# Retention output stage: the two heads of a pair issued side by side, each with its own PSUM bank

A Trainium2 kernel in Tile, reviewed for correctness before it was run.

## The reference

~~~python
import jax, jax.numpy as jnp
from jax import lax
import numpy as np
D_MODEL = 1024
BATCH = 1
SEQ = 1024
DEPTH = 2
GRID_W = 64
CTX_LEN = 256
D_MIX = D_MODEL
D_RET = D_MIX // 2
D_RWKV = D_MIX - D_RET
HEAD_DIM = 64
N_RET_HEADS = D_RET // HEAD_DIM
N_RWKV_HEADS = D_RWKV // HEAD_DIM
RET_CHUNK = 128
LORA_W = 64
LORA_A = 64
SHIFT_K = 3
D_SHIFT = 3 * D_RWKV + LORA_W + LORA_A
D_IN = 4 * D_RET + D_SHIFT + D_RWKV
ROPE_BASE = 10000.0
NORM_EPS = 1e-6
RWKV_GN_EPS = 64e-5
IN_SPLITS = [D_RET, 2 * D_RET, 3 * D_RET, 4 * D_RET, 4 * D_RET + D_SHIFT]
RWKV_SPLITS = [D_RWKV, 2 * D_RWKV, 3 * D_RWKV, 3 * D_RWKV + LORA_W]
kernel_name = 'hymba_retention_rwkv7_prefix_dit'
def rms_norm(x, w):
    xf = x.astype(jnp.float32)
    return xf * lax.rsqrt(jnp.mean(xf * xf, axis=-1, keepdims=True) + NORM_EPS) * w
def adaln(cond, w_mod, b_mod):
    m = jax.nn.silu(cond.astype(jnp.float32)) @ w_mod + b_mod
    return jnp.split(m, 3, axis=-1)
def to_heads(t, n_heads):
    b, l, _ = t.shape
    return t.astype(jnp.float32).reshape(b, l, n_heads, HEAD_DIM).transpose(0, 2, 1, 3)
def rope_1d(xh, pos):
    nf = xh.shape[-1] // 2
    inv = ROPE_BASE ** (-jnp.arange(nf, dtype=jnp.float32) / nf)
    ang = pos[:, None] * inv[None, :]
    cos, sin = jnp.cos(ang), jnp.sin(ang)
    x1, x2 = xh[..., :nf], xh[..., nf:]
    return jnp.concatenate([x1 * cos - x2 * sin, x1 * sin + x2 * cos], axis=-1)
def rope_2d(x, row_pos, col_pos):
    half = x.shape[-1] // 2
    return jnp.concatenate([rope_1d(x[..., :half], row_pos), rope_1d(x[..., half:], col_pos)], axis=-1)
def retention_scan(q, k, v, log_gamma, s0):
    b, h, l, dh = q.shape
    n_chunks = l // RET_CHUNK
    to_chunks = lambda t: t.reshape(b, h, n_chunks, RET_CHUNK, dh).transpose(2, 0, 1, 3, 4)
    lg = log_gamma.astype(jnp.float32)[:, None]
    idx = jnp.arange(RET_CHUNK, dtype=jnp.float32)
    rel = idx[:, None] - idx[None, :]
    decay_mask = jnp.where(rel >= 0, jnp.exp(lg[:, :, None] * jnp.maximum(rel, 0.0)), 0.0)
    q_decay = jnp.exp(lg * (idx + 1.0))[:, :, None]
    k_decay = jnp.exp(lg * (RET_CHUNK - 1.0 - idx))[:, :, None]
    chunk_decay = jnp.exp(lg * RET_CHUNK)[:, :, None]
    def step(s, qkv):
        qc, kc, vc = qkv
        scores = jnp.einsum('bhid,bhjd->bhij', qc, kc) * decay_mask
        inner = jnp.einsum('bhij,bhjd->bhid', scores, vc)
        cross = jnp.einsum('bhid,bhde->bhie', qc * q_decay, s)
        s_new = s * chunk_decay + jnp.einsum('bhjd,bhje->bhde', kc * k_decay, vc)
        return s_new, inner + cross
    s_fin, o = lax.scan(step, s0, (to_chunks(q), to_chunks(k), to_chunks(v)))
    return o.transpose(1, 2, 0, 3, 4).reshape(b, h, l, dh), s_fin
def head_norm_merge(o, norm_w):
    o = o * lax.rsqrt(jnp.mean(o * o, axis=-1, keepdims=True) + NORM_EPS)
    b, h, l, dh = o.shape
    return o.transpose(0, 2, 1, 3).reshape(b, l, h * dh) * norm_w
def retention_branch(ql, kl, vl, qc, kc, vc, row_pos, col_pos, log_gamma, norm_w):
    hd = lambda t: to_heads(t, N_RET_HEADS)
    scale = HEAD_DIM ** -0.5
    ql = rope_2d(hd(ql), row_pos, col_pos)
    kl = rope_2d(hd(kl), row_pos, col_pos) * scale
    vl = hd(vl)
    qc, kc, vc = hd(qc), hd(kc) * scale, hd(vc)
    s0 = jnp.zeros((ql.shape[0], N_RET_HEADS, HEAD_DIM, HEAD_DIM), jnp.float32)
    fl = lambda t: jnp.flip(t, axis=2)
    oc_f, sc_f = retention_scan(qc, kc, vc, log_gamma[0], s0)
    ol_f, _ = retention_scan(ql, kl, vl, log_gamma[0], sc_f)
    oc_b, sc_b = retention_scan(fl(qc), fl(kc), fl(vc), log_gamma[1], s0)
    ol_b, _ = retention_scan(fl(ql), fl(kl), fl(vl), log_gamma[1], sc_b)
    out_l = head_norm_merge(ol_f + fl(ol_b), norm_w)
    out_c = head_norm_merge(oc_f + fl(oc_b), norm_w)
    return out_l, out_c
def centred_conv(x, w):
    k_size = w.shape[0]
    pad = k_size // 2
    l = x.shape[1]
    xp = jnp.pad(x, ((0, 0), (pad, pad), (0, 0)))
    return sum(xp[:, i:i + l] * w[i] for i in range(k_size))
def rwkv7_scan(r, w, k, v, kap, a, s0, reverse):
    xs = tuple(jnp.swapaxes(t, 0, 1) for t in (r, w, k, v, kap, a))
    def step(s, inp):
        r_t, w_t, k_t, v_t, kap_t, a_t = inp
        s_kap = jnp.einsum('bhvk,bhk->bhv', s, kap_t)
        s = (s * w_t[:, :, None, :]
             - s_kap[..., None] * (kap_t * a_t)[:, :, None, :]
             + v_t[..., None] * k_t[:, :, None, :])
        return s, jnp.einsum('bhvk,bhk->bhv', s, r_t)
    s_fin, y = lax.scan(step, s0, xs, reverse=reverse)
    return jnp.swapaxes(y, 0, 1), s_fin
def rwkv_branch(pl, pc, shift_w, w0, w2, a0, a2, k_k, k_a, r_k, ln_w, ln_b):
    def features(p):
        h = centred_conv(p.astype(jnp.float32), shift_w)
        r, k, v, xw, xa = jnp.split(h, RWKV_SPLITS, axis=-1)
        b, l, _ = r.shape
        hs = lambda t: t.reshape(b, l, N_RWKV_HEADS, HEAD_DIM)
        kk = hs(k * k_k)
        kk = kk / jnp.maximum(jnp.sqrt(jnp.sum(kk * kk, axis=-1, keepdims=True)), 1e-12)
        dirs = []
        for d in range(2):
            w_log = -jax.nn.softplus(-(w0[d] + jnp.tanh(xw) @ w2[d])) - 0.5
            decay = jnp.exp(-jnp.exp(w_log))
            a = jax.nn.sigmoid(a0[d] + xa @ a2[d])
            k_mod = k * (1.0 + (a - 1.0) * k_a)
            dirs.append((hs(r), hs(decay), hs(k_mod), hs(v), kk, hs(a)))
        bonus = jnp.sum(hs(r) * hs(k) * r_k, axis=-1, keepdims=True) * hs(v)
        return dirs, bonus
    def readout(y, bonus):
        mu = jnp.mean(y, axis=-1, keepdims=True)
        var = jnp.mean(jnp.square(y - mu), axis=-1, keepdims=True)
        y = (y - mu) * lax.rsqrt(var + RWKV_GN_EPS) * ln_w.reshape(N_RWKV_HEADS, HEAD_DIM) \
            + ln_b.reshape(N_RWKV_HEADS, HEAD_DIM) + bonus
        b, l = y.shape[:2]
        return y.reshape(b, l, D_RWKV)
    dirs_c, bonus_c = features(pc)
    dirs_l, bonus_l = features(pl)
    s0 = jnp.zeros((pl.shape[0], N_RWKV_HEADS, HEAD_DIM, HEAD_DIM), jnp.float32)
    y_c, y_l = 0.0, 0.0
    for d in range(2):
        rev = d == 1
        yc, sc = rwkv7_scan(*dirs_c[d], s0, rev)
        yl, _ = rwkv7_scan(*dirs_l[d], sc, rev)
        y_c = y_c + yc
        y_l = y_l + yl
    return readout(y_l, bonus_l), readout(y_c, bonus_c)
def setup_inputs(seed: int = 0) -> dict:
    key = jax.random.key(seed)
    ks = jax.random.split(key, 24)
    f32 = jnp.float32
    nrm = lambda k, shape, s: jax.random.normal(k, shape, f32) * s
    x = nrm(ks[0], (BATCH, SEQ, D_MODEL), 1.0)
    c = nrm(ks[1], (BATCH, D_MODEL), 1.0)
    ctx = nrm(ks[2], (BATCH, CTX_LEN, D_MODEL), 1.0)
    c_ctx = nrm(ks[3], (D_MODEL,), 1.0)
    norm_w = 1.0 + nrm(ks[4], (DEPTH, D_MODEL), 0.05)
    w_mod = nrm(ks[5], (DEPTH, D_MODEL, 3 * D_MODEL), 0.5 * D_MODEL ** -0.5)
    b_mod = nrm(ks[6], (DEPTH, 3 * D_MODEL), 0.02)
    w_in = nrm(ks[7], (DEPTH, D_MODEL, D_IN), D_MODEL ** -0.5)
    base_lg = jnp.asarray(np.log(1.0 - 2.0 ** (-5.0 - np.arange(N_RET_HEADS))).astype(np.float32))
    ret_log_gamma = base_lg * jnp.exp(nrm(ks[8], (DEPTH, 2, N_RET_HEADS), 0.1))
    ret_norm_w = 1.0 + nrm(ks[9], (DEPTH, D_RET), 0.05)
    base_shift = jnp.array([0.25, 0.5, 0.25], f32)[:, None]
    rwkv_shift_w = base_shift + nrm(ks[10], (DEPTH, SHIFT_K, D_SHIFT), 0.1)
    rwkv_w0 = jnp.linspace(-4.0, 1.0, D_RWKV, dtype=f32) + nrm(ks[11], (DEPTH, 2, D_RWKV), 0.2)
    rwkv_w2 = nrm(ks[12], (DEPTH, 2, LORA_W, D_RWKV), 0.5 * LORA_W ** -0.5)
    rwkv_a0 = nrm(ks[13], (DEPTH, 2, D_RWKV), 0.1)
    rwkv_a2 = nrm(ks[14], (DEPTH, 2, LORA_A, D_RWKV), 0.5 * LORA_A ** -0.5)
    rwkv_k_k = 0.85 + nrm(ks[15], (DEPTH, D_RWKV), 0.05)
    rwkv_k_a = 1.0 + nrm(ks[16], (DEPTH, D_RWKV), 0.05)
    rwkv_r_k = nrm(ks[17], (DEPTH, N_RWKV_HEADS, HEAD_DIM), 0.1)
    rwkv_ln_w = 1.0 + nrm(ks[18], (DEPTH, D_RWKV), 0.05)
    rwkv_ln_b = nrm(ks[19], (DEPTH, D_RWKV), 0.02)
    w_out = nrm(ks[20], (DEPTH, D_MIX, D_MODEL), D_MIX ** -0.5)
    final_norm_w = 1.0 + nrm(ks[21], (D_MODEL,), 0.05)
    return {'x': x, 'c': c, 'ctx': ctx, 'c_ctx': c_ctx, 'norm_w': norm_w, 'w_mod': w_mod,
            'b_mod': b_mod, 'w_in': w_in, 'ret_log_gamma': ret_log_gamma, 'ret_norm_w': ret_norm_w,
            'rwkv_shift_w': rwkv_shift_w, 'rwkv_w0': rwkv_w0, 'rwkv_w2': rwkv_w2, 'rwkv_a0': rwkv_a0,
            'rwkv_a2': rwkv_a2, 'rwkv_k_k': rwkv_k_k, 'rwkv_k_a': rwkv_k_a, 'rwkv_r_k': rwkv_r_k,
            'rwkv_ln_w': rwkv_ln_w, 'rwkv_ln_b': rwkv_ln_b, 'w_out': w_out, 'final_norm_w': final_norm_w}
def reference(x, c, ctx, c_ctx, norm_w, w_mod, b_mod, w_in, ret_log_gamma, ret_norm_w,
              rwkv_shift_w, rwkv_w0, rwkv_w2, rwkv_a0, rwkv_a2, rwkv_k_k, rwkv_k_a, rwkv_r_k,
              rwkv_ln_w, rwkv_ln_b, w_out, final_norm_w):
    f32 = jnp.float32
    seq_len = x.shape[1]
    ROWS = seq_len // GRID_W
    row_pos = jnp.repeat(jnp.arange(ROWS, dtype=f32), GRID_W)
    col_pos = jnp.tile(jnp.arange(GRID_W, dtype=f32), ROWS)
    xl, xc = x, ctx
    for layer in range(DEPTH):
        sh_l, sc_l, g_l = adaln(c, w_mod[layer], b_mod[layer])
        sh_c, sc_c, g_c = adaln(c_ctx, w_mod[layer], b_mod[layer])
        hl = rms_norm(xl, norm_w[layer]) * (1.0 + sc_l[:, None]) + sh_l[:, None]
        hc = rms_norm(xc, norm_w[layer]) * (1.0 + sc_c) + sh_c
        pl = hl @ w_in[layer]
        pc = hc @ w_in[layer]
        ql, kl, vl, gr_l, rw_l, gw_l = jnp.split(pl, IN_SPLITS, axis=-1)
        qc, kc, vc, gr_c, rw_c, gw_c = jnp.split(pc, IN_SPLITS, axis=-1)
        ret_l, ret_c = retention_branch(ql, kl, vl, qc, kc, vc, row_pos, col_pos,
                                        ret_log_gamma[layer], ret_norm_w[layer])
        rwo_l, rwo_c = rwkv_branch(rw_l, rw_c, rwkv_shift_w[layer], rwkv_w0[layer], rwkv_w2[layer],
                                   rwkv_a0[layer], rwkv_a2[layer], rwkv_k_k[layer], rwkv_k_a[layer],
                                   rwkv_r_k[layer], rwkv_ln_w[layer], rwkv_ln_b[layer])
        mix_l = jnp.concatenate([ret_l * jax.nn.silu(gr_l), rwo_l * jax.nn.silu(gw_l)], axis=-1) @ w_out[layer]
        xl = xl + g_l[:, None] * mix_l
        if layer < DEPTH - 1:
            mix_c = jnp.concatenate([ret_c * jax.nn.silu(gr_c), rwo_c * jax.nn.silu(gw_c)], axis=-1) @ w_out[layer]
            xc = xc + g_c * mix_c
    return rms_norm(xl, final_norm_w)
_drawn_inputs = setup_inputs
def setup_inputs(seed=0):
    import zlib
    import numpy as np
    out = dict(_drawn_inputs(seed))
    spreads = {}
    factors = {'ret_norm_w': 5.714,
     'rwkv_w2': 3.35,
     'rwkv_a0': 6.0,
     'rwkv_k_k': 4.043,
     'rwkv_k_a': 2.911,
     'rwkv_ln_w': 5.803,
     'rwkv_ln_b': 8.0}
    for name, (base, spread) in spreads.items():
        noise = np.random.default_rng([zlib.crc32(name.encode()), seed]).standard_normal(out[name].shape)
        drawn = base * np.exp(spread * noise) if base else spread * noise
        out[name] = __import__('jax').numpy.asarray(drawn.astype(out[name].dtype))
    for name, factor in factors.items():
        out[name] = (out[name] * factor).astype(out[name].dtype)
    return out
~~~

## The kernel before

This version passed the check below.

Parts that the change does not touch are left out, as marked.

~~~python
import math
from contextlib import ExitStack
import numpy as np
import concourse.bass as bass
import concourse.tile as tile
from concourse import mybir
from concourse._compat import with_exitstack
F32 = mybir.dt.float32
F32R = mybir.dt.float32r
F16 = mybir.dt.float16
AF = mybir.ActivationFunctionType
ALU = mybir.AluOpType
AX = mybir.AxisListType
PSUM = bass.MemoryType.PSUM
DRAM = bass.MemoryType.DRAM
D = 1024
SEQ = 1024
CTX = 256
TOK = SEQ + CTX
NT = TOK // 128
DEPTH = 2
DH = 64
HALF = 512
NP = 4
GRID_W = 64
EPS = 1e-6
GN_EPS = 64e-5
C2 = 0.5 * math.exp(-0.5)
WS = 16.0
COL_Q, COL_K, COL_V, COL_G = 0, 512, 1024, 1536
COL_RW = 2048
COL_LORA = COL_RW + 1536
COL_GW = COL_RW + 1664
CHUNKS = [(0, 256), (256, 768), (768, 1280)]
CONV = [(0, 256, 0, 256), (256, 512, 256, 514), (512, 768, 511, 769), (768, 1024, 767, 1025), (1024, 1280, 1022, 1280)]
R_SHIFT, R_W0, R_A0, R_KA, R_KK, R_RK, R_LNW, R_LNB, R_RET, R_MOD, R_NORM = 0, 39, 47, 55, 59, 63, 67, 71, 75, 79, 103
N_ROWS = 111
LIVE = 4
LOOK = 3
LANES = 2
WB = 2
RAMP = 5.0
FTB = 1
BKB = 1
CSB = 1
ZB = 2
TAB = 5
TCB = 1
TBB = 4
TZB = 3
RB = 3
WMB = 3
XTB = 4
RETW = 32
NTM = (5, 7)
XB = 4
QUOTA = ((15.0, 15.0), (12.0, 13.0))
# ... lines 58 to 98 left out
CONST_SHAPES = {k: v.shape for k, v in shape_constants().items()}
# ... lines 100 to 108 left out
def hybrid_kernel(ctx: ExitStack, tc: tile.TileContext, a: dict, out: bass.AP, dbg: dict | None = None):
# ... lines 110 to 112 left out
    const = ctx.enter_context(tc.tile_pool(name="const", bufs=1))
    lay = ctx.enter_context(tc.tile_pool(name="lay", bufs=1))
    wp = ctx.enter_context(tc.tile_pool(name="wp", bufs=1))
    pre = ctx.enter_context(tc.tile_pool(name="pre", bufs=1))
    ps = ctx.enter_context(tc.tile_pool(name="ps", bufs=1, space=PSUM))
    dram = ctx.enter_context(tc.tile_pool(name="dram", bufs=1, space=DRAM))
    BANKS = dict(pj=2, fs=1, rt=1, m=1, inv=LANES, sq=1)
    def bank(tag, name):
        return ps.tile([128, 512], F32, tag=tag, name=name, bufs=BANKS[tag])
    def pj(name="pj"):
        return bank("pj", name)
    load = nc.sync.dma_start
    def behind(ins, first):
        tc.add_manual_dep(ins.ins, first.ins.name, mybir.DependencyInfo(mybir.DependencyClass.NoSync, mybir.DependencyReason.DATA),
                          reason="the first product of a bank clears its written bits")
    open_pools = {}
    def open_pool(key, side):
        cm = tc.tile_pool(name=key, bufs=1, side=side)
# ... lines 131 to 136 left out
    def x_tile(tb):
        t = ln_pool.tile([128, D], F32, tag="xt", name="xt", bufs=XTB)
# ... lines 139 to 141 left out
    def cload(name, shape):
        t = const.tile(shape, F32, name=name)
# ... lines 144 to 146 left out
    crow = ln_pool.tile([16, 128], F32, name="crow")
# ... lines 148 to 151 left out
    bones32 = ln_pool.tile([128, 128], F32, name="bones32")
    load(bones32, a["c_bo"])
    kdix = cload("c_kd", [128, 4])
    id16 = const.tile([128, 64], F16, name="id16")
    lvm = const.tile([128, 2, 6, 64], F16, name="lvm")
    nc.vector.tensor_copy(id16[0:64], ident[0:64, 0:64])
    nc.vector.tensor_copy(id16[64:128], ident[64:128, 64:128])
    mhalf = const.tile([128, 1], F32, name="mhalf")
    nc.vector.memset(mhalf, -0.5)
    ones = const.tile([128, 64], F32, name="ones")
    nc.vector.memset(ones, 1.0)
    rowf = const.tile([128, 1], F32, name="rowf")
    nc.vector.memset(rowf, 1.0)
    nc.vector.memset(rowf[0:64], -0.5)
    bones = const.tile([128, 128], F32R, name="bones")
    nc.vector.tensor_copy(bones, bones32)
    bones2 = const.tile([128, 2], F32, name="bones2")
    nc.vector.tensor_copy(bones2, bones32[:, 0:128:64])
    modr = [const.tile([128, 2, 24], F32, name=f"modr{l}") for l in range(DEPTH)]
    ring = {}
    at = {}
    def make_rings(sp):
        def ringof(nm, n, shape, dt):
            ring[nm] = [sp.tile(shape, dt, name=f"{nm}{k}") for k in range(n)]
# ... lines 176 to 188 left out
    def dscr(shape, name):
        return dram.tile(shape, F32, name=name)
# ... lines 191 to 207 left out
    def t256(name, ring="ta"):
        pool = open_pools["ret"][1] if ring == "tb" else pre
        return pool.tile([128, 256], F32, tag=ring, name=name, bufs=dict(ta=TAB, tb=TBB)[ring])
    silu = const.tile([128, 16], F32, name="silu")
    def adaln_start():
        p = pj("pcT")
        nc.tensor.transpose(p[:, 0:16], crow, ident[0:16, 0:16])
        th = const.tile([128, 16], F32, name="cth")
# ... lines 216 to 218 left out
    def adaln(pool, spans, tag):
        pt = bank(tag, "pmod")
        for k in range(8):
            wm = pool.tile([128, 2048], F32, tag="wm", name="wm", bufs=WMB)
# ... lines 223 to 229 left out
        ms = pool.tile([128, 512], F32, tag="ms", name="ms", bufs=2)
# ... lines 231 to 264 left out
    def w_block(src, c0, rows=tuple(range(8))):
        halves = []
        for r0 in range(0, len(rows), 4):
            hi = wp.tile([128, 4, 128], F16, tag="whi", name="whi", bufs=WB)
            lo = wp.tile([128, 4, 128], F16, tag="wlo", name="wlo", bufs=WB)
            for q in range(r0, min(r0 + 4, len(rows)), 2):
                ks = slice(q - r0, q - r0 + 2)
                raw = wp.tile([128, 2, 128], F32, tag="wraw", name="wraw", bufs=RB)
# ... lines 273 to 279 left out
    SIDES = ("left", "right")
    def norm_chunk(pool, l, h, mod, tiles, rs, get):
        n = 128 * len(tiles)
        pb = bank("m", "prsb")
        for i in range(len(tiles)):
            nc.tensor.matmul(pb[:, 128 * i:128 * i + 128], rs[:, i:i + 1].to_broadcast([128, 128]), ident, start=True, stop=True)
        rsb = pool.tile([128, 512], F32, tag="rsb", name="rsb", bufs=2 - l)
        nc.scalar.copy(rsb[:, 0:n], pb[:, 0:n])
        c = 1 if tiles[0] < 2 else 0
        for k in range(8):
            tm = pool.tile([128, 512], F32, tag="ntm", name="ntm", bufs=NTM[l])
# ... lines 291 to 306 left out
    LN_TILES = ([0, 1], [2, 3, 4, 5], [6, 7, 8, 9])
    OUT_TILES = ([0, 1], [4, 5, 6, 7], [3, 8], [2, 9])
    EARLY, LATE = (0, 1, 2, 4, 5, 6), (3, 7)
    h = None
    rss, xres = {}, {}
    for l in range(DEPTH):
# ... lines 313 to 316 left out
        prow = lay.tile([N_ROWS, 128], F32, tag="prow", name="prow")
# ... lines 318 to 323 left out
        load(prow[R_RK:R_RK + 4, :], a["rwkv_r_k"][l].rearrange("(b h) n -> b (h n)", h=2))
        pp = bank("m", "pprm")
        nc.tensor.transpose(pp[:, 0:N_ROWS], prow, ident[0:N_ROWS, 0:N_ROWS])
        prm = lay.tile([128, N_ROWS], F32, tag="prm", name="prm")
        nc.vector.tensor_copy(prm, pp[:, 0:N_ROWS])
        hprm = lay.tile([128, 24], F32, tag="hprm", name="hprm")
        nc.vector.tensor_scalar(hprm[:, 0:20], prm[:, R_W0:R_W0 + 20], 0.5, None, ALU.mult)
        nc.vector.tensor_scalar(hprm[:, 20:24], prm[:, R_RET:R_RET + 4], 0.5 / WS ** 2, None, ALU.mult)
        ka2 = lay.tile([128, 4], F32, tag="ka2", name="ka2")
# ... lines 333 to 345 left out
        def modulation(b0, n, key, scaled):
            t = lay.tile([128, 2, 8], F32, tag=f"mod{key}", name=f"mod{key}")
            nc.vector.tensor_tensor(t, modr[l][:, :, b0:b0 + 8],
                                    prm[:, R_MOD + b0:R_MOD + b0 + 8].unsqueeze(1).to_broadcast([128, 2, 8]), ALU.add)
            if scaled:
                nc.vector.tensor_scalar(t, t, 1.0, None, ALU.add)
                nc.vector.tensor_tensor(t, t, prm[:, R_NORM:R_NORM + 8].unsqueeze(1).to_broadcast([128, 2, 8]), ALU.mult)
            return t
        hp = open_pool(f"h{l}", side)
        h = (hp.tile([128, 8, TOK], F16, name="h_hi"), hp.tile([128, 8, TOK], F16, name="h_lo"))
        h_hi, h_lo = h
        if l == 0:
            lp = ln_pool
            stage = [lp.tile([128, 8, 128 * len(tiles)], F32, name=f"xs{ci}") for ci, tiles in enumerate(LN_TILES)]
            for ci, tiles in enumerate(LN_TILES):
                nt = len(tiles)
                rs = lay.tile([128, 4], F32, tag=f"rs{ci}", name="rs")
                hs = lp.tile([128, 4, 2], F32, tag="hs", name="hs", bufs=2)
                rss[ci] = rs
                xt = []
                for i, tb in enumerate(tiles):
                    t = x_tiles[tb] if tb < XTB else x_tile(tb)
                    for q in range(2):
                        junk = lp.tile([128, 512], F32, tag="ntm", name="junk", bufs=NTM[0])
# ... lines 370 to 374 left out
                for k in range(8):
                    p = bank(("inv", "m")[k % 2], "pxt")
                    for i, t in enumerate(xt):
                        nc.tensor.transpose(p[:, 128 * i:128 * i + 128], t[:, 128 * k:128 * k + 128], ident)
                    (nc.scalar.copy if k % 2 else nc.vector.tensor_copy)(stage[ci][:, k, :], p[:, 0:128 * nt])
                if ci == 0:
                    adaln(lp, [(0, 0, 4)], "sq")
            mod = dict(A=modulation(8, 8, "A", True), B=modulation(0, 8, "B", False))
            for ci, tiles in enumerate(LN_TILES):
                norm_chunk(lp, l, h, mod, tiles, rss.pop(ci), lambda k: stage[ci][:, k, :])
            for tiles, x in zip(LN_TILES, stage):
                load(x_v[:, :, 128 * tiles[0]:128 * tiles[-1] + 128], x)
            lv32 = lp.tile([128, 768], F32, tag="xt", name="lv32", bufs=XTB)
            load(lv32, a["c_lv"])
            nc.vector.tensor_copy(lvm.rearrange("p d n t -> p (d n t)"), lv32)
        else:
            mod = dict(A=modulation(8, 8, "A", True), B=modulation(0, 8, "B", False))
            lp = open_pool("nm", side)
            for tiles in OUT_TILES:
# ... lines 394 to 399 left out
        def project_steps(c0, pieces, sink):
            halves = w_block(w_in, c0)
            for piece in pieces:
                t0, t1 = piece[0], piece[1]
                m0, m1 = piece[2:] if len(piece) == 4 else (t0, t1)
                p = pj("pproj")
                n = m1 - m0
                for hf in range(2):
# ... lines 408 to 414 left out
                sink(p, m0, t0, t1)
                yield 24 * (m1 - m0) / 2400
        def conv(dst, p, m0, t0, t1, b):
            o, n = t0 - m0, t1 - t0
            a0 = 1 if t0 in (0, CTX) else 0
            a1 = 1 if t1 in (CTX, TOK) else 0
            c = pre.tile([128, 258], F32, tag="tc", name="craw", bufs=TCB)
            w = n + 2 - a0 - a1
            nc.scalar.activation(c[:, a0:a0 + w], p[:, o - 1 + a0:o - 1 + a0 + w], AF.Copy, scale=1.0 / WS)
            CENTRE(dst, c[:, 1:n + 1], shw(1, b))
            nc.vector.scalar_tensor_tensor(dst[:, a0:n], c[:, a0:n], shw(0, b), dst[:, a0:n], ALU.mult, ALU.add)
            nc.vector.scalar_tensor_tensor(dst[:, 0:n - a1], c[:, 2:n + 2 - a1], shw(2, b), dst[:, 0:n - a1], ALU.mult, ALU.add)
        out_tiles = list(range(2, NT)) if last else list(range(NT))
        lgb = lay.tile([128, 16], F32, tag="lgb", name="lgb")
        load(lgb, a["ret_log_gamma"][l].rearrange("d h -> (d h)").unsqueeze(0).to_broadcast([128, 16]))
        lgc = lay.tile([128, 8], F32, tag="lgc", name="lgc")
        for hh in range(2):
            nc.vector.tensor_copy(lgc[64 * hh:64 * hh + 64, :], lgb[64 * hh:64 * hh + 64, hh:16:2])
        order = [list(range(NT)), [1, 0] + list(range(NT - 1, 1, -1))]
        def rope(x, t0, t1):
            if t0 < CTX:
                return
            for u in range(t0, t1, 256):
                cs, sn, sw = t256("ropec"), t256("ropes"), t256("rsw")
                load(cs, a["c_cos"][:, u - CTX:u - CTX + 256])
                load(sn, a["c_sin"][:, u - CTX:u - CTX + 256])
# ... lines 441 to 445 left out
        def ret_keys(rp, c):
            kt = c["kt"] = (pre.tile([128, TOK], F32, tag="pk", name="kt") if rp == NP - 1 else
                            open_pools["ret"][1].tile([128, TOK], F32, tag="rk", name="kt"))
            def sink(p, m0, t0, t1):
                nc.scalar.activation(kt[:, t0:t1], p[:, 0:t1 - t0], AF.Copy, scale=0.125 / WS)
                rope(kt[:, t0:t1], t0, t1)
            yield from project_steps(COL_K + 128 * rp, CHUNKS, sink)
        def ret_states(rp, c):
            sp, kt = open_pools["ret"][1], c["kt"]
            qt = c["qt"] = sp.tile([128, TOK], F32, tag="qt", name="qt")
            vt = c["vt"] = sp.tile([128, NT, 128], F32, tag="vtk", name="vtk")
            def qsink(p, m0, t0, t1):
                nc.scalar.activation(qt[:, t0:t1], p[:, 0:t1 - t0], AF.Copy, scale=1.0 / WS)
                rope(qt[:, t0:t1], t0, t1)
            def vsink(p, m0, t0, t1):
                vch = [t256("vch") for _ in range(0, t1 - t0, 256)]
                for u, x in enumerate(vch):
                    nc.scalar.activation(x, p[:, 256 * u:256 * u + 256], AF.Copy, scale=1.0 / WS)
                p = bank("fs", "pvv")
                for u, x in enumerate(vch):
                    for j in range(2):
                        nc.tensor.transpose(p[:, 256 * u + 128 * j:256 * u + 128 * j + 128], x[:, 128 * j:128 * j + 128], ident)
                nc.scalar.copy(vt[:, t0 // 128:t1 // 128, :].rearrange("p g c -> p (g c)"), p[:, 0:t1 - t0])
            yield from project_steps(COL_V + 128 * rp, CHUNKS, vsink)
            dec = c["dec"] = sp.tile([128, 2, 2, 2], F32, tag="dec", name="dec")
            cd = sp.tile([128, 2], F32, tag="cd", name="cd")
            dmask = c["dmask"] = sp.tile([128, 2, 128], F32, tag="dmk", name="dmask")
            for d in range(2):
                nc.scalar.activation(cd[:, d:d + 1], lgc[:, 4 * d + rp:4 * d + rp + 1], AF.Exp, scale=128.0)
            rel, tri = [t256(nm, "tb").rearrange("p (d t) -> p d t", d=2) for nm in ("rel", "tri")]
            load(rel, a["c_rel"][:, 0:2])
            load(tri, a["c_rel"][:, 2:4])
            for hh in range(2):
                t2 = t256("dmt", "tb").rearrange("p (d t) -> p d t", d=2)
                for d in range(2):
                    col = lgb[:, 8 * d + 2 * rp + hh:8 * d + 2 * rp + hh + 1]
                    for w in range(2):
                        nc.scalar.activation(dec[:, w, d, hh:hh + 1], kdix[:, 2 * w + d:2 * w + d + 1], AF.Exp, scale=col)
                    nc.scalar.activation(t2[:, d, :], rel[:, d, :], AF.Exp, scale=col)
                nc.vector.tensor_tensor(t2, t2, tri, ALU.mult)
                nc.vector.tensor_tensor(dmask[:, hh, :], t2[:, 0, :], t2[:, 1, :], ALU.add)
            def states(j):
                pk = bank("rt", "pkt")
                nc.tensor.transpose(pk[:, 0:128], kt[:, 128 * j:128 * j + 128], ident)
                kk = t256("kkd", "tb").rearrange("p (d c) -> p d c", d=2)
                for d in range(2):
                    nc.vector.tensor_tensor(kk[:, d, :].rearrange("p (h c) -> p h c", h=2),
                                            pk[:, 0:128].rearrange("p (h c) -> p h c", h=2),
                                            dec[:, 0, d, :].unsqueeze(2).to_broadcast([128, 2, 64]), ALU.mult)
                for d in range(2):
                    for hh in range(2):
                        nc.tensor.matmul(pk[64 * hh:64 * hh + 64, 128 + 64 * d:192 + 64 * d], kk[:, d, 64 * hh:64 * hh + 64],
                                         vt[:, j, 64 * hh:64 * hh + 64], start=True, stop=True)
                for d in range(2):
                    i = order[d].index(j)
                    if i + 1 < NT:
                        nc.scalar.copy(sbp[order[d][i + 1]][:, 64 * d:64 * d + 64], pk[:, 128 + 64 * d:192 + 64 * d])
            def own_states():
                for j in range(NT):
                    states(j)
                    yield 0.43
            def queries():
                yield from project_steps(COL_Q + 128 * rp, lat_chunks, qsink)
                if rp < NP - 1:
                    yield from ret_gates(rp)
            yield from merge(own_states(), 4.3, queries(), 26)
            for d in range(2):
                for i in range(2, NT):
                    x = sbp[order[d][i]][:, 64 * d:64 * d + 64]
                    nc.vector.scalar_tensor_tensor(x, sbp[order[d][i - 1]][:, 64 * d:64 * d + 64], cd[:, d:d + 1], x,
                                                   ALU.mult, ALU.add)
        def ret_gates(rp):
            def gsink(p, m0, t0, t1):
                load(rgat_d[:, t0:t1], gate_of(p))
            yield from project_steps(COL_G + 128 * rp, [(128 * j, 128 * j + 256) for j in out_tiles[::2]], gsink)
        def ret_out(rp, c, pairs):
            sp = open_pools["ret"][1]
            kt, qt, vt, dec, dmask = [c[x] for x in ("kt", "qt", "vt", "dec", "dmask")]
            def inner(j0, hh, ob):
                r, hc = slice(64 * hh, 64 * hh + 64), slice(64 * hh, 64 * hh + 64)
                pa = bank(("rt", "fs")[hh] if rp == NP - 1 else "rt", "pss")
                pv = pa.rearrange("p (s n t) -> p s n t", s=2, n=2)
                for n in range(2):
                    sl = slice(128 * (j0 + n), 128 * (j0 + n) + 128)
                    nc.tensor.matmul(pv[:, 0, n, :], kt[r, sl], qt[r, sl], start=True, stop=True)
                for n in range(2):
                    sl = slice(128 * (j0 + n), 128 * (j0 + n) + 128)
                    nc.tensor.matmul(pv[:, 1, n, :], qt[r, sl], sbp[j0 + n][r, :], start=True, stop=True)
                sm = t256("smk", "tb").rearrange("p (n t) -> p n t", n=2)
                nc.vector.tensor_tensor(sm, pv[:, 0], dmask[:, hh, :].unsqueeze(1).to_broadcast([128, 2, 128]), ALU.mult)
                nc.scalar.activation(ob[:, :, hc], pv[:, 1, :, 0:64], AF.Copy, scale=dec[:, 1, 0, hh:hh + 1])
                nc.vector.scalar_tensor_tensor(ob[:, :, hc], pv[:, 1, :, 64:128], dec[:, 1, 1, hh:hh + 1], ob[:, :, hc],
                                               ALU.mult, ALU.add)
                for n in range(2):
                    nc.tensor.matmul(pv[:, 0, n, 0:64], sm[:, n, :], vt[:, j0 + n, hc], start=True, stop=True)
                nc.vector.tensor_tensor(ob[:, :, hc], pv[:, 0, :, 0:64], ob[:, :, hc], ALU.add)
            def tail(j0, ob):
                t0 = 128 * j0
                sq = t256("rsq", "tb").rearrange("p (g c) -> p g c", c=64)
                nc.scalar.activation(sq.rearrange("p g c -> p (g c)"), ob.rearrange("p n c -> p (n c)"), AF.Square)
                st = sp.tile([128, 4], F32, tag="rst", name="rst", bufs=2)
                nc.vector.tensor_reduce(st, sq, AX.X, ALU.add)
                nc.vector.tensor_scalar(st, st, 1.0 / DH, EPS, ALU.mult, ALU.add)
                rr = sp.tile([128, 4], F32, tag="rrr", name="rrr", bufs=2)
                pow_mhalf(rr, st)
                obv = ob.rearrange("p n (h c) -> p (n h) c", h=2)
                nc.vector.tensor_tensor(obv, obv, rr.unsqueeze(2).to_broadcast([128, 4, 64]), ALU.mult)
                pt = bank("rt", "pot")
                for n in range(2):
                    nc.tensor.transpose(pt[:, 128 * n:128 * n + 128], ob[:, n, :], ident)
                mx = t256("rmx", "tb")
                load(mx, rgat_d[:, t0:t0 + 256])
                nc.vector.scalar_tensor_tensor(mx, pt[:, 0:256], hret(rp), mx, ALU.mult, ALU.mult)
                load(mix_d[rp][:, t0:t0 + 256], mx)
            prev = None
            for j0 in pairs:
                ob = sp.tile([128, 2, 128], F32, tag="ob", name="ob", bufs=2)
                for hh in range(2):
                    inner(j0, hh, ob)
                    yield 1.1
                if prev is not None:
                    tail(*prev)
                    yield 0.43
                prev = (j0, ob)
            tail(*prev)
            yield 0.43
        def gate_of(p):
            th = t256("gth")
            nc.scalar.activation(th, p[:, 0:256], AF.Tanh, scale=0.5 / WS)
            gs = t256("gs")
            nc.vector.scalar_tensor_tensor(gs, th, 1.0, p[:, 0:256], ALU.add, ALU.mult)
            return gs
        def lora():
            def sink(p, m0, t0, t1):
                la = t256("la")
                conv(la, p, m0, t0, t1, 12)
                nc.scalar.activation(la[0:64], la[0:64], AF.Tanh)
                for i in range(2):
                    for q in range(2):
                        load(la_d[i, 64 * q:64 * q + 64, t0:t1], la[64 * i:64 * i + 64])
            yield from project_steps(COL_LORA, CONV, sink)
        def tz(name):
            return pre.tile([128, 2, 256], F32, tag="tz", name=name, bufs=TZB)
        def zstage(p):
# ... lines 590 to 594 left out
            wz = pre.tile([128, 2, 256], F16, tag="wz", name="wz")
            nc.scalar.activation(wz, raw, AF.Copy, scale=WS)
            nc.vector.scalar_tensor_tensor(wz[64:128], raw[64:128], WS, wz[64:128], ALU.mult, ALU.subtract)
            for t0, t1, _, _ in CONV:
                la = tz("lap")
                load(la, la_d[:, :, t0:t1].rearrange("i p t -> p i t"))
                for i in range(2):
                    lh, ll = [pre.tile([128, 256], F16, tag="lr", name=nm, bufs=4) for nm in ("lh", "ll")]
                    nc.scalar.copy(lh, la[:, i])
                    nc.vector.tensor_tensor(ll, la[:, i], lh, ALU.subtract)
                    pz = pj("pz")
                    for d in range(2):
                        for q, lq in enumerate((lh, ll)):
# ... lines 608 to 610 left out
                    for d in range(2):
                        nc.scalar.activation(th[:, d], pz[:, 256 * d:256 * d + 256], AF.Tanh,
                                             bias=(ha0 if i else hw0)(d, p), scale=0.5 / WS)
                    if i == 1:
                        nc.vector.tensor_scalar(th, th, 1.0, None, ALU.add)
                    load(feat_d[p][i:7 - i:6 - 2 * i, :, t0:t1].rearrange("d p t -> p d t"), th)
                yield 0.86
        def head_sums(dst, x):
            xh, xl = [pre.tile([128, 256], F32R, tag="tr", name=nm, bufs=4) for nm in ("xh", "xlo")]
            nc.scalar.copy(xh, x)
            nc.gpsimd.tensor_tensor(xl, x, xh.bitcast(F32), ALU.subtract)
            nc.tensor.matmul(dst, bones, xh, start=True, stop=False)
            nc.tensor.matmul(dst, bones, xl, start=False, stop=True)
        def features(p):
            kt = pre.tile([128, TOK], F32, tag="pk", name="pk")
            def ksink(pp, m0, t0, t1):
                kc = kt[:, t0:t1]
                conv(kc, pp, m0, t0, t1, 4 + p)
                load(feat_d[p][2][:, t0:t1], kc)
                sq = t256("psq")
                nc.scalar.activation(sq, kc, AF.Square, scale=pcol(R_KK, p))
                pp = bank("fs", "pks")
                for j in range(2):
                    nc.tensor.matmul(pp[:, 264 + 2 * j:266 + 2 * j], sq[:, 128 * j:128 * j + 128], bones2, start=True, stop=True)
                rn = pre.tile([128, 4], F32, tag="rn", name="rn", bufs=2)
                nc.vector.tensor_scalar(rn, pp[:, 264:268], 1e-24, None, ALU.max)
                pow_mhalf(rn, rn)
                for j in range(2):
                    for hh in range(2):
                        i = 2 * j + hh
                        nc.tensor.matmul(pp[64 * hh:64 * hh + 64, 128 * j:128 * j + 128],
                                         rn[:, i:i + 1].to_broadcast([128, 64]), ident, start=True, stop=True)
                kp = t256("pkp")
                nc.vector.scalar_tensor_tensor(kp, kc, pcol(R_KK, p), pp[:, 0:256], ALU.mult, ALU.mult)
                load(feat_d[p][3][:, t0:t1], kp)
            def rsink(pp, m0, t0, t1):
                rc = t256("prc")
                conv(rc, pp, m0, t0, t1, p)
                load(feat_d[p][4][:, t0:t1], rc)
                nc.vector.scalar_tensor_tensor(kt[:, t0:t1], rc, pcol(R_RK, p), kt[:, t0:t1], ALU.mult, ALU.mult)
            def vsink(pp, m0, t0, t1):
                vc = t256("pvc")
                conv(vc, pp, m0, t0, t1, 8 + p)
                pp = bank("fs", "pvt")
                for j in range(2):
                    nc.tensor.transpose(pp[:, 128 * j:128 * j + 128], vc[:, 128 * j:128 * j + 128], ident)
                vs = t256("vs")
                nc.scalar.copy(vs, pp[:, 0:256])
                load(vt_d[p][t0:t1, :].rearrange("(j q) c -> q j c", q=128), vs.rearrange("q (j c) -> q j c", c=128))
                if last and t0 < CTX:
                    return
                head_sums(pp[:, 256:512], kt[:, t0:t1])
                nc.vector.tensor_tensor(vc, pp[:, 256:512], vc, ALU.mult)
                load(bon_d[p][:, t0:t1], vc)
            for w in project_steps(COL_RW + 512 + 128 * p, CONV, ksink):
                yield w + 0.4
            rp = project_steps(COL_RW + 128 * p, CONV[1:] if last else CONV, rsink)
            yield from (rp if p else merge(zstage(p), 4.3, rp, 13))
            for w in project_steps(COL_RW + 1024 + 128 * p, CONV, vsink):
                yield w + 0.8
        def gates(p):
            def sink(pp, m0, t0, t1):
                load(gat_d[p][:, t0:t1], gate_of(pp))
            yield from project_steps(COL_GW + 128 * p, [(t, t + 256) for t in range(CTX if last else 0, TOK, 256)], sink)
        def mix_in(pool, tiles, b, key, bufs):
            n = 128 * len(tiles)
            mh = pool.tile([128, n], F16, tag=f"mh{key}", name="mh", bufs=bufs)
            ml = pool.tile([128, n], F16, tag=f"ml{key}", name="ml", bufs=bufs)
            for u in range(0, len(tiles), 2):
                raw = pre.tile([128, 2, 256], F32, tag="tz", name="mraw", bufs=TZB)[:, 0]
                for o, t0, m in _runs(tiles[u:u + 2]):
                    load(raw[:, o:o + m], mix_d[b][:, t0:t0 + m])
                piece = slice(128 * u, 128 * u + 256)
                nc.scalar.copy(mh[:, piece], raw)
                at["ml"] = at.get("ml", 0) + 1
                (nc.gpsimd if at["ml"] % 3 == 0 else nc.vector).tensor_tensor(ml[:, piece], raw, mh[:, piece], ALU.subtract)
            return mh, ml
        def out_sum(x, tiles, k, parts):
            c = 1 if tiles[0] < 2 else 0
            p = pj("pout")[:, 0:128 * len(tiles)]
            for i, ((hi, lo), (mh, ml)) in enumerate(parts):
                nc.tensor.matmul(p, hi, mh, start=(i == 0), stop=False)
# ... lines 693 to 695 left out
        def out_part(chunks, key, stay):
# ... lines 697 to 701 left out
            for k in range(8):
# ... lines 703 to 707 left out
                for tiles, ms in zip(chunks, mix):
                    if stay:
                        x = xres[tiles[0]][:, k, :]
                    else:
                        x = om.tile([128, 256], F32, tag="xo", name="xo", bufs=XB)
# ... lines 713 to 715 left out
                    if not stay:
                        for o, t0, m in _runs(tiles):
                            load(x_d[k][:, t0:t0 + m], x[:, o:o + m])
                    yield 3 * len(ms) * 128 * len(tiles) / 2400
            close_pool(key)
        def out_last_weights(q):
            raw = wp.tile([128, 2, 128], F32, tag="wraw", name="wraw", bufs=RB)
# ... lines 723 to 725 left out
        def x_in(pool, tiles):
            idx = OUT_TILES.index(tiles)
            x = xres[tiles[0]] = pool.tile([128, 8, 128 * len(tiles)], F32, name=f"x{idx}")
# ... lines 729 to 733 left out
        def out_last(tiles):
# ... lines 735 to 746 left out
            rs = rss[tiles[0]] = lay.tile([128, 4], F32, tag=f"rs{idx}", name="rs")
            hs = lay.tile([128, 4, 2], F32, tag="hs", name="hs", bufs=2)
            for i, tb in enumerate(tiles):
                pt = []
                for q in range(2):
                    p = bank("inv" if i % 2 and "scan" not in open_pools else ("rt", "fs")[q], "pxo")
                    for k in range(4):
                        nc.tensor.transpose(p[:, 128 * k:128 * k + 128], x[:, 4 * q + k, 128 * i:128 * i + 128], ident)
                    sq = xp.tile([128, 512], F32, tag="osq", name="osq", bufs=2)
                    nc.scalar.activation(sq, p, AF.Square, accum_out=hs[:, i, q:q + 1])
                    pt.append(p)
                u = slice(i, i + 1)
                if last or i + 1 == len(tiles):
                    u = u if last else slice(0, i + 1)
                    nc.vector.tensor_tensor(rs[:, u], hs[:, u, 0], hs[:, u, 1], ALU.add)
                    nc.vector.tensor_scalar(rs[:, u], rs[:, u], 1.0 / D, EPS, ALU.mult, ALU.add)
                    pow_mhalf(rs[:, u], rs[:, u])
                if last:
                    for q in range(2):
                        cols = slice(512 * q, 512 * q + 512)
                        y = open_pools["fin"][1].tile([128, 512], F32, tag="yfin", name="yfin", bufs=3)
                        nc.vector.scalar_tensor_tensor(y, pt[q], rs[:, u], late["fw"][:, cols], ALU.mult, ALU.mult)
                        load(out[0, 128 * (tb - 2):128 * (tb - 2) + 128, cols], y)
        HR = [slice(0, 64), slice(64, 128)]
        orders = [list(range(NT)), [1, 0] + list(range(NT - 1, 1, -1))]
        def prep(sp, p, s):
            skip_y = last and s < 2
            t0 = [128 * orders[d][s] for d in range(2)]
            ft = sp.tile([128, 10, 2, 64], F32, tag="ft", name="ft", bufs=FTB)
            uv = sp.tile([128, 2, 2, 128], F32, tag="uv", name="uv", bufs=2)
            nc.gpsimd.memset(uv[0:64], 0.0)
            for i in range(2):
                for d in range(2):
                    t = t0[d] + 64 * (i if d == 0 else 1 - i)
                    load(ft[:, 5 * d:5 * d + 5, i, :], feat_d[p][2 * d:2 * d + 5, :, t:t + 64].rearrange("s p t -> p s t"))
                    load(uv[64:128, i, d, :], vt_d[p][t:t + 64, :])
            twt, tat, kx, kap, rx = [ft[:, j0:j0 + st + 1:st].rearrange("p d i t -> p i d t")
                                     for j0, st in ((0, 9), (1, 7), (2, 3), (3, 3), (4, 3))]
            cs = turn("cs")
            for i in range(2):
                nc.vector.tensor_tensor_scan(cs[:, i, 0, 64:0:-1], ones[:, 0:64], twt[:, i, 0, ::-1], 0.0, ALU.add, ALU.add)
                nc.vector.tensor_tensor_scan(cs[:, i, 1, 1:65], ones[:, 0:64], twt[:, i, 1, :], 0.0, ALU.add, ALU.add)
            ep = sp.tile([128, 2, 2, 66], F32, tag="ep", name="ep", bufs=1)
            em = sp.tile([128, 2, 2, 66], F32, tag="em", name="em", bufs=1)
            flat = lambda t: t.rearrange("p i d t -> p (i d t)")
            nc.scalar.activation(flat(em), flat(cs), AF.Exp, scale=-C2)
            nc.scalar.activation(flat(ep), flat(cs), AF.Exp, scale=C2)
            two = lambda t: t.rearrange("p i d t -> p i (d t)")
            exc = lambda t: two(t)[:, :, 2:130]
            inc = lambda t: t[:, :, :, 1:65]
            f = sp.tile([128, 2, 2], F32, tag="f", name="f", bufs=LIVE + 2)
            nc.gpsimd.tensor_copy(f, two(em)[:, :, 1:131:129])
            own = sp.tile([128, 2, 2, 128], F32, tag="own", name="own", bufs=LIVE)
            bk = sp.tile([128, 2, 2, 128], F32, tag="bk", name="bk", bufs=BKB)
# ... lines 801 to 811 left out
        def prep2(sp, c):
            own, bk, skip_y = c["own"], c["bk"], c["skip_y"]
            q1 = 64 if skip_y else 128
            gq = sp.tile([128, 2, 2, 2, 128], F32, tag="gq", name="gq", bufs=LIVE)
            bt = sp.tile([128, 2, 2, 128], F32, tag="bt", name="bt", bufs=LIVE)
# ... lines 817 to 835 left out
            il = sp.tile([128, 2, 2, 64], F32, tag="il", name="il", bufs=1)
# ... lines 837 to 843 left out
            ID = [(i, d) for i in range(2) for d in range(2)]
# ... lines 845 to 849 left out
            for n in range(6):
                tzn = sp.tile([128, 2, 2, 64], F16, tag=f"tz{lane}", name="tz", bufs=2)
# ... lines 852 to 861 left out
                else:
                    xx = sp.tile([128, 2, 2, 64], F16, tag=f"xx{lane}", name="xx", bufs=1)
# ... lines 864 to 870 left out
                    elif n == 4:
                        tt = sp.tile([128, 2, 2, 64], F16, tag=f"tt{lane}", name="tt", bufs=1)
# ... lines 873 to 895 left out
            z1 = sp.tile([128, 2, 2, 64], F16, tag="z1", name="z1", bufs=1)
# ... lines 897 to 899 left out
            z2 = sp.tile([128, 2, 2, 64], F32, tag="z2", name="z2", bufs=ZB)
            nc.vector.tensor_tensor(z2, q, tt, ALU.add)
            c.update(gq=gq, bt=bt, z2=z2)
        def seq(sp, cur, nxt, st, ys):
            s, uv, gq, bt, z2, own = cur["s"], cur["uv"], cur["gq"], cur["bt"], cur["z2"], cur["own"]
            if s == 0:
                st = sp.tile([128, 2, 64], F32, tag="st", name="st", bufs=3)
                nc.gpsimd.memset(st, 0.0)
            for i in range(2):
# ... lines 909 to 924 left out
                w = sp.tile([128, 2, 64], F32, tag="w", name="w", bufs=2)
# ... lines 926 to 930 left out
                if nf is not None:
                    sf = sp.tile([128, 2, 64], F32, tag="sf", name="sf", bufs=1)
# ... lines 933 to 947 left out
                if nf is not None:
                    st = sp.tile([128, 2, 64], F32, tag="st", name="st", bufs=3)
                    for d in range(2):
                        nc.vector.scalar_tensor_tensor(st[:, d, :], pq[:, 2, d, :], nf[:, d:d + 1], sf[:, d, :], ALU.mult, ALU.add)
                if not cur["skip_y"]:
                    for d in range(2):
# ... lines 954 to 956 left out
                        else:
                            if m not in ys:
                                ys[m] = sp.tile([128, 2, 64], F32, tag="ym", name="ym", bufs=10)
# ... lines 960 to 962 left out
        def readout(sp, p, s, j0, j1, ys):
            yc = sp.tile([128, 2, 2, 64], F32, tag="yc", name="yc", bufs=1)
            sm = sp.tile([128, 2, 2], F32, tag="gsm", name="gsm", bufs=2)
# ... lines 966 to 970 left out
            sq = sp.tile([128, 4, 64], F32, tag="yb", name="gsq", bufs=1)
            ycf = yc.rearrange("p n c v -> p (n c) v")
            nc.scalar.activation(sq, ycf, AF.Square)
            st = sp.tile([128, 4], F32, tag="gst", name="gst", bufs=2)
            nc.vector.tensor_reduce(st, sq, AX.X, ALU.add)
            nc.vector.tensor_scalar(st, st, 1.0 / DH, GN_EPS, ALU.mult, ALU.add)
            rr = sp.tile([128, 4], F32, tag="grr", name="grr", bufs=2)
# ... lines 978 to 985 left out
            bo = sp.tile([128, 2, 128], F32, tag="bo", name="bo", bufs=1)
            gt = sp.tile([128, 2, 128], F32, tag="gt", name="gt", bufs=1)
# ... lines 988 to 991 left out
            yb = sp.tile([128, 2, 128], F32, tag="yb", name="yb", bufs=1)
# ... lines 993 to 996 left out
            if p == NP - 1 and s >= 8 and "xl" in open_pools and not dbg:
                xl, idx = open_pools["xl"][1], OUT_TILES.index([j0, j1])
                mh = xl.tile([128, 256], F16, tag=f"mh{idx}7", name="mhd")
                ml = xl.tile([128, 256], F16, tag=f"ml{idx}7", name="mld")
# ... lines 1001 to 1033 left out
        def out_stream():
            cut = len(out_order) - 2
            def first():
# ... lines 1037 to 1039 left out
                ws[:] = [ow.tile([128, 2, D], dt, name=nm) for nm, dt in (("wlh", F16), ("wll", F16))]
# ... lines 1041 to 1051 left out
            if last:
                fp = open_pool("fin", side)
                late["fw"] = fp.tile([128, D], F32, name="fw")
# ... lines 1055 to 1073 left out
        sbp[:] = [rp.tile([128, 128], F32, name=f"sbp{j}") for j in range(NT)]
# ... lines 1075 to 1117 left out
_INS = ['x', 'c', 'ctx', 'c_ctx', 'norm_w', 'w_mod', 'b_mod', 'w_in', 'ret_log_gamma', 'ret_norm_w',
        'rwkv_shift_w', 'rwkv_w0', 'rwkv_w2', 'rwkv_a0', 'rwkv_a2', 'rwkv_k_k', 'rwkv_k_a', 'rwkv_r_k',
        'rwkv_ln_w', 'rwkv_ln_b', 'w_out', 'final_norm_w']
_OUTS = [((1, SEQ, D), 'float32')]
def kernel(**inputs):
# ... lines 1123 to 1133 left out
    for key, arr in arrays.items():
        args[key[3:-5]] = nc.dram_tensor(key, arr.shape, _mybir.dt.from_np(arr.dtype), kind="ExternalInput").ap()
    outs = []
    for i, (shape, dtype) in enumerate(_OUTS):
        dt = _mybir.dt.from_np(_np.dtype(dtype))
        outs.append(nc.dram_tensor(f"out_{i}_dram", shape, dt, kind="ExternalOutput").ap())
# ... lines 1140 to 1145 left out
~~~

## The change

The retention output step used to finish one head of a pair before starting the other, in most pairs through the single `rt` bank. The new `inner` handles both heads in one call. It alternates their 64-row products on the tensor engine, so that head 0 on partitions 0-63 and head 1 on partitions 64-127 can overlap in the array. Head 0 writes the `rt` bank and head 1 writes a `pj` bank (`fs` for the last pair), after which each head is masked, scaled and multiplied by its values as before.

~~~diff
--- before.py
+++ after.py
@@ -520,26 +520,29 @@
             yield from project_steps(COL_G + 128 * rp, [(128 * j, 128 * j + 256) for j in out_tiles[::2]], gsink)
         def ret_out(rp, c, pairs):
             sp = open_pools["ret"][1]
             kt, qt, vt, dec, dmask = [c[x] for x in ("kt", "qt", "vt", "dec", "dmask")]
-            def inner(j0, hh, ob):
-                r, hc = slice(64 * hh, 64 * hh + 64), slice(64 * hh, 64 * hh + 64)
-                pa = bank(("rt", "fs")[hh] if rp == NP - 1 else "rt", "pss")
-                pv = pa.rearrange("p (s n t) -> p s n t", s=2, n=2)
+            def inner(j0, ob):
+                r = [slice(64 * hh, 64 * hh + 64) for hh in range(2)]
+                pa = [bank("rt", "pss"), bank("fs" if rp == NP - 1 else "pj", "pss")]
+                pv = [x.rearrange("p (s n t) -> p s n t", s=2, n=2) for x in pa]
                 for n in range(2):
                     sl = slice(128 * (j0 + n), 128 * (j0 + n) + 128)
-                    nc.tensor.matmul(pv[:, 0, n, :], kt[r, sl], qt[r, sl], start=True, stop=True)
+                    for hh in range(2):
+                        nc.tensor.matmul(pv[hh][:, 0, n, :], kt[r[hh], sl], qt[r[hh], sl], start=True, stop=True)
                 for n in range(2):
                     sl = slice(128 * (j0 + n), 128 * (j0 + n) + 128)
-                    nc.tensor.matmul(pv[:, 1, n, :], qt[r, sl], sbp[j0 + n][r, :], start=True, stop=True)
-                sm = t256("smk", "tb").rearrange("p (n t) -> p n t", n=2)
-                nc.vector.tensor_tensor(sm, pv[:, 0], dmask[:, hh, :].unsqueeze(1).to_broadcast([128, 2, 128]), ALU.mult)
-                nc.scalar.activation(ob[:, :, hc], pv[:, 1, :, 0:64], AF.Copy, scale=dec[:, 1, 0, hh:hh + 1])
-                nc.vector.scalar_tensor_tensor(ob[:, :, hc], pv[:, 1, :, 64:128], dec[:, 1, 1, hh:hh + 1], ob[:, :, hc],
-                                               ALU.mult, ALU.add)
-                for n in range(2):
-                    nc.tensor.matmul(pv[:, 0, n, 0:64], sm[:, n, :], vt[:, j0 + n, hc], start=True, stop=True)
-                nc.vector.tensor_tensor(ob[:, :, hc], pv[:, 0, :, 0:64], ob[:, :, hc], ALU.add)
+                    for hh in range(2):
+                        nc.tensor.matmul(pv[hh][:, 1, n, :], qt[r[hh], sl], sbp[j0 + n][r[hh], :], start=True, stop=True)
+                for hh in range(2):
+                    sm = t256("smk", "tb").rearrange("p (n t) -> p n t", n=2)
+                    nc.vector.tensor_tensor(sm, pv[hh][:, 0], dmask[:, hh, :].unsqueeze(1).to_broadcast([128, 2, 128]), ALU.mult)
+                    nc.scalar.activation(ob[:, :, r[hh]], pv[hh][:, 1, :, 0:64], AF.Copy, scale=dec[:, 1, 0, hh:hh + 1])
+                    nc.vector.scalar_tensor_tensor(ob[:, :, r[hh]], pv[hh][:, 1, :, 64:128], dec[:, 1, 1, hh:hh + 1],
+                                                   ob[:, :, r[hh]], ALU.mult, ALU.add)
+                    for n in range(2):
+                        nc.tensor.matmul(pv[hh][:, 0, n, 0:64], sm[:, n, :], vt[:, j0 + n, r[hh]], start=True, stop=True)
+                    nc.vector.tensor_tensor(ob[:, :, r[hh]], pv[hh][:, 0, :, 0:64], ob[:, :, r[hh]], ALU.add)
             def tail(j0, ob):
                 t0 = 128 * j0
                 sq = t256("rsq", "tb").rearrange("p (g c) -> p g c", c=64)
                 nc.scalar.activation(sq.rearrange("p g c -> p (g c)"), ob.rearrange("p n c -> p (n c)"), AF.Square)
@@ -559,11 +562,10 @@
                 load(mix_d[rp][:, t0:t0 + 256], mx)
             prev = None
             for j0 in pairs:
                 ob = sp.tile([128, 2, 128], F32, tag="ob", name="ob", bufs=2)
-                for hh in range(2):
-                    inner(j0, hh, ob)
-                    yield 1.1
+                inner(j0, ob)
+                yield 2.2
                 if prev is not None:
                     tail(*prev)
                     yield 0.43
                 prev = (j0, ob)
~~~

## The check

The check is the build for the chip, then a run in the instruction-level simulator with its race detector on. The run must end, and the outputs must be finite and agree with the reference within bounds. The ways it can end:

A. it passes
B. a data race: two accesses to the same memory (SBUF, PSUM or DRAM) that nothing orders, a PSUM bank conflict among them
C. a semaphore race: a wait that different increments can meet, or an increment or clear that is not ordered with a wait and can change what the wait sees
D. deadlock or hang: instructions wait on each other for ever, whether the build finds the cycle, the simulator stops, or the run times out
E. NaN or inf turns up in an output or on the way
F. wrong values: finite, but they differ from the reference by more than the check allows
G. a read of memory that was never written or still holds another tile's data, or an access out of bounds
H. the build refuses the kernel: no space, an operand or instruction that the hardware rules do not allow, or a check of the builder such as low-precision accumulation
I. the chip stops the program with an error

## The review, before the run

**PSUM banks and slots.** `BANKS` gives pj=2, fs=1, rt=1, m=1, inv=2, sq=1, eight banks in all, and the change adds none. `inner` now holds two banks at once: `pa = [bank("rt", "pss"), bank("fs" if rp == NP - 1 else "pj", "pss")]`.

A slot deadlock would need a `pj` holder that waits for `rt` while `inner` holds `rt` and waits for `pj`. In `project_steps` a `pj` tile is written, read by `sink(p, m0, t0, t1)` and finished before `yield`. The visible parts of `zstage` and `out_sum` have the same shape. None of them needs `rt`.

`inner` has no yield inside, so both its banks are dead in program order before another stream runs. Tiles of one tag are first written in code order, so, where each holder is finished in program order before the next tile that needs its slot, the earliest unissued instruction finds its slot freed by earlier work. Even one `pj` bank held across a yield elsewhere would leave the second free.

For the last pair, `fs` is taken with `rt`. `vsink` and `ksink`, which use `fs`, also finish within a step.

**Row tiles in one bank.** The PSUM page of the Trainium skill says that different row tiles must not write one bank at the same time. Alternating heads would break this if both shared a bank. Here `pv[0]` is always `rt` and `pv[1]` always another bank, so each bank sees one row tile until the 128-row `sm` product. That product depends on the DVE mask, which depends on the scores.

**Written bits.** Every product in `inner` has `start=True, stop=True` and nothing accumulates. A later start clears bits over the bank but leaves the data, so `pv[hh][:, 1]` survives the `pv[hh][:, 0, n, 0:64]` writes. This matches the old code.

**Bank collisions.** DVE reads `pv[hh][:, 0]`, ACT reads `pv[hh][:, 1, :, 0:64]` and PE rewrites the score columns. All three use the same tile, and the framework orders same-bank pairs within a tile. Head 1's PE writes go to a different bank from head 0's reads.

**Overwriting scores.** `pv[hh][:, 0, n, 0:64]` is written only after `sm` has read both score blocks. The order comes from the read of `sm[:, n, :]` and from the write-after-read on the bank.

**SBUF rings.** Two `smk` tiles per chunk pair from `tb` (4 slots), as before; each is dead after its head. `ob` has 2 slots: the current one and the one in `prev`. `tail(*prev)` still runs after the next pair's `inner`.

**Indices.** `r[hh]` stands for both old slices, `r` and `hc`, which were equal. The lhsT `kt[r[hh], sl]` and rhs `qt[r[hh], sl]` start on the same partition. `sbp[j0 + n][r[hh], :]` is 64 by 128 into a 128-column block. Four blocks of 128 fp32 fill 512 columns, one bank. `dmask[:, hh, :]`, `dec[:, 1, 0, hh:hh + 1]` and `vt[:, j0 + n, r[hh]]` are unchanged in meaning. `sl` is set in each `n` loop before use.

**Uninitialised reads.** Both score blocks and both state blocks of each bank are written before any read: two `n` loops times two heads, eight products.

**Numerics.** Operands, dtypes and the order of the three writes into `ob` are the same per head.

**Least trusted place.** `yield 2.2` replaces two `yield 1.1`. The total weight per pair is unchanged, but the stream is handed over in larger steps. Emission order across streams therefore moves slightly, and `merge` and the driver loop are not shown. A consumer relying on weights alone for order, such as `rgat_d` gates against `load(mx, rgat_d[:, t0:t0 + 256])`, could be emitted on the wrong side. For pairs 0 to 2 the gates are written inside `ret_states`, before `ret_out` uses its results, which closes it there. The last pair's gate call is in hidden code. The visible branch on `"xl" in open_pools` tests state rather than position, so it should tolerate the shift.

Chances: A 0.91, B 0.02, C 0.005, D 0.025, E 0.005, F 0.015, G 0.01, H 0.01, I 0.

Forecast: A

## The result

The version passed the check. It also gave the right result on a Trainium2 chip.

## Why

The change holds because it reorders independent work and gives the second accumulator its own bank. No operand, dtype or per-head sum changes.

**Row tiles and banks.** The new order puts a head-0 product on partitions 0-63 next to a head-1 product on partitions 64-127. The PSUM page of the Trainium skill says that writes from different row tiles to one bank at the same time collide. The line `pa = [bank("rt", "pss"), bank("fs" if rp == NP - 1 else "pj", "pss")]` keeps the two heads on different tags, so on different banks, for every `rp`. Aiming both heads at column blocks of one bank could have broken this rule. That variant was not run.

**Slots.** `BANKS` already sums to eight: 2+1+1+1+2+1. `inner` now holds two banks, but their tags are disjoint. It has no yield inside, so every access to both banks is in the code before another stream continues.

`project_steps` writes its `pj` tile and calls `sink(p, m0, t0, t1)` before its yield, and the printed parts of the other `pj` users show no yield while the tile is in use. No printed holder of `pj` or `fs` asks for `rt` while holding it, so the printed code forms no circle of waits. Had `inner` yielded between its products with both banks live, another stream could have come between them in code order. That was not run.

**Score columns used again.** `pv[hh][:, 0, n, 0:64]` receives the value product on top of the scores. The stationary operand `sm[:, n, :]` is the output of the masking `tensor_tensor`, which reads both score blocks of `pv[hh][:, 0]`. The product therefore cannot start before that read is done. Issuing it from an unmasked copy, or masking one `n` at a time after the first product, would need a fresh check of this order.

**Written bits.** Each product has `start=True, stop=True`. A start clears the bits of the bank but not its data, so the state block `pv[hh][:, 1]` stays readable, and nothing accumulates onto a block whose bits were cleared. A two-product sum in this bank, with another start in between, would lose its first part.

**Accumulation into `ob`.** For each head the ScalarE copy, the DVE multiply-add and the final add touch the same columns `ob[:, :, r[hh]]` in the old order. The two heads write disjoint columns. Using `r[hh]` for rows and for columns is right because both old slices were `64 * hh` to `64 * hh + 64`. A value width different from the key width would have needed two slices.

**Ring counts.** Each chunk pair still takes two `smk` tiles from the `tb` ring of four, now in one `inner` call, and `ob` still has two slots. The second slot keeps the tile in `prev` alive until `tail(*prev)`.

**Stream weights.** The one `yield 2.2` equals two of `yield 1.1`, so the weight per pair is the same and the step is coarser.

The evidence does not show whether the products overlap in time or whether the kernel got faster. The code that merges `ret_out` with other streams is left out, so the pass and the chip run are the only evidence that the coarser step suits it. No run with a part removed is shown.

## On a chip

The evidence does not say whether the simulator catches two row tiles that write one bank at the same time. On silicon, the Trainium skill's PSUM page says, this gives an error or silently wrong sums. The code keeps the two heads in separate banks, and the run on a Trainium2 chip gave the right result.

## The review in hindsight

The forecast was right. The deciding steps were that "each bank sees one row tile until the 128-row `sm` product" and that "`inner` has no yield inside". Together they closed the collision and the slot deadlock as far as the printed lines go.

One argument was thinner than it looked. The review said the `sm` product waits because it "depends on the DVE mask, which depends on the scores". That data path covers the score products but not the state products, which write the same bank and come after the scores. The framework's ordering of accesses to one bank within a tile closes the gap. It puts the `sm` product after the ScalarE and DVE reads of the state block, and those reads wait for the state products. Matmuls also complete in issue order, but that alone does not keep two row tiles from overlapping in time.

The place of least trust, `yield 2.2`, was rightly left partly open, since the merging code is not printed. The pass shows no harm from it.

## What to carry to other kernels

When products of two heads on different partition halves write the same PSUM quadrants and are interleaved on the tensor engine, give each half its own PSUM bank for as long as both are in flight. Count the banks held at the same time against the slots of each tag, and check that no other holder waits for one of them in the opposite order. Where a bank's columns are overwritten by a later product, find the operand that carries the dependency on the last read. Check that it or another ordering covers every earlier read and write of that bank.
